# A change to a kernel

A Trainium2 kernel in Tile. Each change is traced through the code before it is run; then its result is given, and at the end why.

## The inputs

From the reference program:

~~~python
D_MODEL = 1024
BATCH = 1
SEQ = 512
DEPTH = 2
HEAD_DIM = 64
A_Q_HEADS = 8
A_KV_HEADS = 2
A_GROUP = A_Q_HEADS // A_KV_HEADS
A_WINDOW = 128
A_BLOCK = 128
B_HEADS = 8
GRID_W = 64
NA_KH = 8
NA_KW = 16
RET_HEADS = 8
RET_DK = D_MODEL // RET_HEADS
RET_DV = 2 * D_MODEL // RET_HEADS
RET_CHUNK = 128
D_FF = 4 * D_MODEL
N_EVEN = (DEPTH + 1) // 2
N_ODD = DEPTH // 2
EVEN_SPLITS = (A_Q_HEADS * HEAD_DIM, A_KV_HEADS * HEAD_DIM, A_KV_HEADS * HEAD_DIM,
               B_HEADS * HEAD_DIM, B_HEADS * HEAD_DIM, B_HEADS * HEAD_DIM)
EVEN_IN = sum(EVEN_SPLITS)
EVEN_MIX = (A_Q_HEADS + B_HEADS) * HEAD_DIM
ODD_SPLITS = (RET_HEADS * RET_DK, RET_HEADS * RET_DK, RET_HEADS * RET_DV, RET_HEADS * RET_DV)
ODD_IN = sum(ODD_SPLITS)
ODD_MIX = RET_HEADS * RET_DV
RMS_EPS = 1e-6
GN_EPS = 1e-5
kernel_name = 'hybrid_swa_natten_retention_encoder'
_drawn_inputs = setup_inputs
def setup_inputs(seed: int = 0) -> dict:
    key = jax.random.key(seed)
    ks = jax.random.split(key, 20)
    f32 = jnp.float32
    def nrm(k, shape, scale):
        return jax.random.normal(k, shape, f32) * scale
    def gain(k, shape):
        return 1.0 + 0.02 * jax.random.normal(k, shape, f32)
    hr = jnp.arange(RET_HEADS, dtype=f32)
    gamma = 1.0 - 2.0 ** (-5.0 - hr)
    base_logit = jnp.log(gamma) - jnp.log1p(-gamma)
    return {
        'x': nrm(ks[0], (BATCH, SEQ, D_MODEL), 1.0),
        'attn_norm_e': gain(ks[1], (N_EVEN, D_MODEL)),
        'w_in_e': nrm(ks[2], (N_EVEN, D_MODEL, EVEN_IN), D_MODEL ** -0.5),
        'q_norm_a': gain(ks[3], (N_EVEN, HEAD_DIM)),
        'k_norm_a': gain(ks[4], (N_EVEN, HEAD_DIM)),
        'sink_a': nrm(ks[5], (N_EVEN, A_Q_HEADS), 0.5),
        'q_norm_b': gain(ks[6], (N_EVEN, HEAD_DIM)),
        'k_norm_b': gain(ks[7], (N_EVEN, HEAD_DIM)),
        'rpb_b': nrm(ks[8], (N_EVEN, B_HEADS, 2 * NA_KH - 1, 2 * NA_KW - 1), 0.02),
        'w_out_e': nrm(ks[9], (N_EVEN, EVEN_MIX, D_MODEL), EVEN_MIX ** -0.5),
        'ret_norm_o': gain(ks[10], (N_ODD, D_MODEL)),
        'w_in_o': nrm(ks[11], (N_ODD, D_MODEL, ODD_IN), D_MODEL ** -0.5),
        'decay_fwd_o': base_logit[None] + nrm(ks[12], (N_ODD, RET_HEADS), 0.05),
        'decay_bwd_o': base_logit[None] + nrm(ks[13], (N_ODD, RET_HEADS), 0.05),
        'ret_gn_o': gain(ks[14], (N_ODD, ODD_MIX)),
        'w_out_o': nrm(ks[15], (N_ODD, ODD_MIX, D_MODEL), ODD_MIX ** -0.5),
        'mlp_norm': gain(ks[16], (DEPTH, D_MODEL)),
        'w_mlp_in': nrm(ks[17], (DEPTH, D_MODEL, D_FF), D_MODEL ** -0.5),
        'w_mlp_out': nrm(ks[18], (DEPTH, D_FF, D_MODEL), D_FF ** -0.5),
    }
def setup_inputs(seed=0):
    import zlib
    import numpy as np
    out = dict(_drawn_inputs(seed))
    spreads = {}
    factors = {'attn_norm_e': 6.672,
     'q_norm_a': 8.0,
     'k_norm_a': 8.0,
     'sink_a': 8.0,
     'q_norm_b': 8.0,
     'k_norm_b': 8.0,
     'rpb_b': 8.0,
     'ret_norm_o': 3.334,
     'ret_gn_o': 22.415,
     'mlp_norm': 7.427}
    for name, (base, spread) in spreads.items():
        noise = np.random.default_rng([zlib.crc32(name.encode()), seed]).standard_normal(out[name].shape)
        drawn = base * np.exp(spread * noise) if base else spread * noise
        out[name] = __import__('jax').numpy.asarray(drawn.astype(out[name].dtype))
    for name, factor in factors.items():
        out[name] = (out[name] * factor).astype(out[name].dtype)
    return out
~~~

## The kernel

This version passes the check below. Parts that the changes do not touch are left out, as marked.

~~~python
from contextlib import ExitStack
import numpy as np
import concourse.bass as bass
import concourse.tile as tile
from concourse import mybir
from concourse._compat import with_exitstack
F32 = mybir.dt.float32
F32R = mybir.dt.float32r
AF = mybir.ActivationFunctionType
ALU = mybir.AluOpType
PSUM = bass.MemoryType.PSUM
DRAM = bass.MemoryType.DRAM
P = 128
S = 512
D = 1024
KT = D // P
DFF = 4096
NB = S // P
HD = 64
RMS_EPS = 1e-6
GN_EPS = 1e-5
BIG = 1e30
V_ATTN, V_RET, V_MLP, V_GN, V_QA, V_KA, V_QB, V_KB = 0, 8, 16, 32, 48, 49, 50, 51
N_VEC = 52
# ... lines 25 to 43 left out
):
# ... lines 45 to 47 left out
    V = nc.vector
    G = nc.gpsimd
    consts = ctx.enter_context(tc.tile_pool(name="consts", bufs=1))
    resid = ctx.enter_context(tc.tile_pool(name="resid", bufs=1))
    wpool = ctx.enter_context(tc.tile_pool(name="wpool", bufs=2))
    stat = ctx.enter_context(tc.tile_pool(name="stat", bufs=1))
    psum = ctx.enter_context(tc.tile_pool(name="psum", bufs=1, space=PSUM))
    dram = ctx.enter_context(tc.tile_pool(name="dram", bufs=1, space=DRAM))
    def acc():
        return psum.tile([P, 512], F32, tag="acc", bufs=4, name="acc")
    def aux():
        return psum.tile([P, 512], F32, tag="aux", bufs=4, name="aux")
    ident = consts.tile([P, P], F32, name="ident")
    nc.scalar.dma_start(ident, ident_d)
    ones_r = consts.tile([P, P], F32R, name="ones_r")
    V.memset(ones_r[:].bitcast(F32), 1.0)
    gv = consts.tile([P, N_VEC], F32, name="gv")
    nc.scalar.dma_start(gv, vecs)
    hb = consts.tile([P, 24], F32, name="hb")
    nc.gpsimd.dma_start(hb, heads.partition_broadcast(P))
    idle = aux()
    for _ in range(8):
        mm(idle[:, :P], ones_r, ones_r, start=True, stop=True)
    isl = consts.tile([P, 8], F32, name="isl")
    for h in range(8):
        G.memset(isl[:, h : h + 1], 2.0 ** (h + 1))
    gq = consts.tile([P, 2], F32, name="gq")
    V.tensor_scalar(gq[:, 0:1], gv[:, V_QA : V_QA + 1], -0.125, None, op0=ALU.mult)
    V.tensor_scalar(gq[:, 1:2], gv[:, V_QB : V_QB + 1], -0.125, None, op0=ALU.mult)
    nsink = consts.tile([P, 8], F32, name="nsink")
    V.tensor_scalar(nsink, hb[:, 0:8], -1.0, None, op0=ALU.mult)
    rstd_c = consts.tile([P, 8], F32, name="rstd_c")
    consts.tile([P, 80], F32, name="filler")
    def after(ins, before):
        tc.add_manual_dep(
            ins,
            before.name,
            mybir.DependencyInfo(mybir.DependencyClass.NoSync, mybir.DependencyReason.DATA),
            reason="issue order",
        )
    def rsqrt_small(dst, v, n, pool):
        l = pool.tile([P, n], F32, tag=f"rq_l{n}", bufs=2, name="rq_l")
        act(l, v, AF.Ln)
        r0 = pool.tile([P, n], F32, tag=f"rq_r{n}", bufs=2, name="rq_r")
        act(r0, l, AF.Exp, scale=-0.5)
        t = pool.tile([P, n], F32, tag=f"rq_t{n}", bufs=2, name="rq_t")
        V.tensor_tensor(t, v, r0, op=ALU.mult)
        V.tensor_tensor(t, t, r0, op=ALU.mult)
        V.scalar_tensor_tensor(t, t, 3.0, r0, op0=ALU.subtract, op1=ALU.mult)
        V.tensor_scalar(dst, t, -0.5, None, op0=ALU.mult)
    LOAD = -1.0
    turn = [0]
    def load_w(srcs, kc, ahead=60, pieces=1, behind=None):
        raw = wpool.tile([P, 1024], F32, tag="wraw", bufs=3, name="wraw")
# ... lines 102 to 117 left out
        hi = wpool.tile([P, 1024], F32R, tag="whi", bufs=2, name="whi")
        lo = wpool.tile([P, 1024], F32R, tag="wlo", bufs=2, name="wlo")
# ... lines 120 to 137 left out
        return hv, lv
    def proj_a(w, r0, nk, c0, xs, evac):
        ps = [acc(), acc()]
        chunks = {}
        def weights(kb):
            if kb not in chunks:
                rows = slice(r0 + kb * P, r0 + min(kb + 4, nk) * P)
                chunks[kb] = load_w([w[rows, c0 : c0 + 256]], 4)
            return chunks[kb]
# ... lines 147 to 153 left out
        for m in range(2):
            evac(m, ps[m])
    def proj_b_items(srcs, ncols, xs, evac):
        ps, chunk = [], {}
        kc = 1024 // 512
        items = []
        def load(kb):
            chunk[kb] = load_w([s[kb * P : (kb + kc) * P, :] for s in srcs], kc, 20)
        def piece(kb, t):
# ... lines 163 to 179 left out
        return items
    def proj_a_items(w, r0, nk, c0, xs, evac):
        ps, chunk = [], {}
        items = []
        def load(kb):
            rows = slice(r0 + kb * P, r0 + min(kb + 4, nk) * P)
            chunk[kb] = load_w([w[rows, c0 : c0 + 256]], 4, 20)
# ... lines 187 to 203 left out
        return items
    def proj_b(srcs, ncols, xs, evac, pre=None, post=None, mid=None):
        ps = [acc() for _ in range(NB)]
        first = None
        kc = 1024 // 512
        def products(kb, k, t, hi, lo):
            xh, xl = xs[kb + k]
            lh = xh[:, t * P : (t + 1) * P]
            ll = xl[:, t * P : (t + 1) * P]
            o = ps[t][:, :ncols]
            mm(o, lh, hi[:, k, :ncols], start=kb + k == 0, stop=False)
            mm(o, lh, lo[:, k, :ncols], start=False, stop=False)
            mm(o, ll, hi[:, k, :ncols], start=False, stop=kb + k == KT - 1)
# ... lines 217 to 242 left out
    xT = [resid.tile([P, S], F32, tag=f"xT{d}", name=f"xT{d}") for d in range(KT)]
    def new_xg():
        return [
            (
                resid.tile([P, S], F32R, tag=f"xh{d}", name=f"xh{d}"),
                resid.tile([P, S], F32R, tag=f"xl{d}", name=f"xl{d}"),
            )
            for d in range(KT)
        ]
    def split_gain(dst, src, gain):
        h, l = dst
        return (
            act(h, src, AF.Copy, scale=gain),
            V.scalar_tensor_tensor(l, src, gain, h.bitcast(F32), op0=ALU.mult, op1=ALU.subtract),
        )
    class Norm:
        def __init__(self, vec):
            self.vec = vec
            self.xg = new_xg()
            self.sum = stat.tile([P, S], F32, tag="sqsum", name="sqsum")
            self.n = 0
        def add(self, d):
            split_gain(self.xg[d], xT[d], gv[:, self.vec + d : self.vec + d + 1])
            if self.n == 0:
                act(self.sum, xT[d], AF.Square)
            else:
                sq = stat.tile([P, S], F32, tag="sq", bufs=2, name="sq")
                act(sq, xT[d], AF.Square)
                (G if self.vec == V_MLP else V).tensor_tensor(self.sum, self.sum, sq, op=ALU.add)
            self.n += 1
        def rows(self):
            pb = aux()
            h = stat.tile([P, S], F32R, tag="rstd_b", name="sum_h")
            l = stat.tile([P, S], F32R, tag="sq", bufs=2, name="sum_l")
# ... lines 277 to 280 left out
            v = stat.tile([P, S], F32, tag="sq", bufs=2, name="nv")
            V.tensor_scalar(v, pb, 1.0 / D, RMS_EPS, op0=ALU.mult, op1=ALU.add)
            r = stat.tile([P, S], F32, tag="rstd_b", name="rstd_b")
            t = stat.tile([P, S], F32, tag="sq", bufs=2, name="nt")
# ... lines 285 to 291 left out
    def cols(row):
        pc = aux()
        for t in range(NB):
            nc.tensor.transpose(
                pc[:, 2 * t : 2 * t + 2], row[0:2, t * P : (t + 1) * P], ident[0:2, 0:2]
            )
        V.tensor_copy(rstd_c, pc[:, 0:8])
        return rstd_c
    def even_mixer(next_norm):
        es = ExitStack()
        pool = es.enter_context(tc.tile_pool(name="even", bufs=1))
        tiny = es.enter_context(tc.tile_pool(name="even_tiny", bufs=1))
        xg = new_xg()
        scr_v = [dram.tile([S, P], F32, name=f"scr_v{i}") for i in range(4)]
        def qk_unit(dtype=F32R):
            return pool.tile([P, 2, S], dtype, tag="qk", bufs=10, name="qk")
# ... lines 308 to 336 left out
        def keep_x(d0):
            nc.scalar.copy(xT[d0], held[d0])
            V.tensor_copy(xT[d0 + 1], held[d0 + 1])
        mixa_f = pool.tile([P, 4, S], F32, name="mixa_f")
        rstd = tiny.tile([P, NB], F32, name="rstd")
        def token_norms():
            ssq = tiny.tile([P, 4, NB], F32, name="ssq")
# ... lines 344 to 357 left out
            v = tiny.tile([P, NB], F32, name="ssv")
            V.tensor_scalar(v, ssq[:, 0], 1.0 / D, RMS_EPS, op0=ALU.mult, op1=ALU.add)
            rsqrt_small(rstd, v, NB, tiny)
        dist = pool.tile([P, 384], F32, name="dist")
        mask = pool.tile([P, 768], F32, name="mask")
        marks = []
        class HeadNorm:
            def __init__(self, raw, dsts, extra=None):
                self.raw, self.dsts, self.extra = raw, dsts, extra
                self.nh = sum(2 if lo is None else 1 for _, _, lo, _ in dsts)
                self.qn = {}
                self.ss = tiny.tile([P, NB, 6], F32, tag="ss", bufs=2, name="ss")
            def add(self, t):
                nh = self.nh
                sq = pool.tile([P, 8, HD], F32, tag="qn", bufs=3, name="qsq")
                r3 = self.raw[:, t, : nh * HD].rearrange("p (h d) -> p h d", h=nh)
                act(sq[:, :nh], r3, AF.Square)
                V.tensor_reduce(
                    self.ss[:, t, :nh], sq[:, :nh], axis=mybir.AxisListType.X, op=ALU.add
                )
            def finish(self, order):
                nh, extra = self.nh, self.extra
                self.rs = tiny.tile([P, NB, nh], F32, tag=f"rs{nh}", bufs=2, name="rs")
                v = tiny.tile([P, NB, nh], F32, tag=f"sv{nh}", bufs=2, name="sv")
# ... lines 382 to 391 left out
            def scale(self, j):
                h = sum(2 if d[2] is None else 1 for d in self.dsts[:j])
                n = 2 if self.dsts[j][2] is None else 1
                qn = pool.tile([P, 8, HD], F32, tag="qn", bufs=3, name="qn")
# ... lines 396 to 437 left out
        def raw_tile():
            return pool.tile([P, NB, 384], F32, tag="raw", bufs=1, name="raw")
        def v_split(h, l, raw, eng=V):
            nc.scalar.copy(h, raw)
            eng.tensor_tensor(l, raw, h.bitcast(F32), op=ALU.subtract)
        k_a = (qk_unit(), qk_unit())
        q_a = [qk_unit() for _ in range(4)]
        va = pool.tile([P, NB, 2, 2, HD], F32R, name="va")
        gqa, gka = gq[:, 0:1], gv[:, V_KA : V_KA + 1]
        gqb, gkb = gq[:, 1:2], gv[:, V_KB : V_KB + 1]
        def head_dsts(g, unit, nb):
            return [(g, unit, None, nb)]
        def key_dsts(g, unit, nb):
            return [(g, unit[0][:, e], unit[1][:, e], nb) for e in range(2)]
# ... lines 452 to 454 left out
        def ev_a0(t, ps):
# ... lines 456 to 467 left out
            )
        def store_v(i, raw, t):
            scr = scr_v[i][:].rearrange("(b r c) f -> r b c f", b=8, r=8)
            for r in range(2):
                nc.sync.dma_start(scr[2 * t + r], raw[r * HD : (r + 1) * HD, t, 256:384])
# ... lines 473 to 478 left out
        def ev_a1(t, ps):
            marks.append(
                act(raw_a1[:, t], ps[:, :384], AF.Copy, scale=rstd[:, t : t + 1]).ins
            )
            store_v(0, raw_a1, t)
            norm_a1.add(t)
            if t == NB - 1:
                places["a1"] = norm_a1.finish(range(2))
        def scores(ps, bias, scale, init, nm, sm, dst):
            V.tensor_tensor_reduce(
                out=dst,
                in0=ps,
                in1=bias,
                op0=ALU.add,
                op1=ALU.min,
                scale=scale,
                scalar=init,
                accum_out=nm,
            )
            act(dst, dst, AF.Exp, bias=nm, scale=-1.0, accum_out=sm)
        def small(tag):
            return tiny.tile([P, 4], F32, tag=tag, bufs=4, name=tag)
        def normalise(p, r, i):
            if i % 2:
                act(p, p, AF.Copy, scale=r)
            else:
                V.tensor_scalar(p, p, r, None, op0=ALU.mult)
        def p_tile():
            return pool.tile([P, 384], F32, tag="p", bufs=8, name="p")
        def pt_split(pt, n):
            h = pool.tile([P, 512], F32R, tag="pth", bufs=3, name="pth")
            l = pool.tile([P, 512], F32R, tag="ptl", bufs=3, name="ptl")
            nc.scalar.copy(h[:, :n], pt[:, :n])
            V.tensor_tensor(l[:, :n], pt[:, :n], h[:, :n].bitcast(F32), op=ALU.subtract)
            return h, l
        def pv_mm(o, v, ph, pl, start, stop, chain=None):
            v = v.rearrange("p a d -> p (a d)")
            a = mm(o, v, ph, start=start, stop=False, skip_group_check=True)
            b = mm(o, v, pl, start=False, stop=stop, skip_group_check=True)
            if chain is not None:
                for i in (a, b):
                    if chain:
                        after(i.ins, chain[-1])
                    chain.append(i.ins)
        def o_sum(dst, e, lo, hi):
            nc.scalar.copy(dst, lo if e == 0 else hi)
            V.tensor_tensor(dst, hi if e == 0 else lo, dst, op=ALU.add)
        class Window:
            def __init__(self, kv, n):
                self.kv, self.n = kv, n
                self.k0, self.k1 = max(n - 1, 0), min(n + 2, NB)
            def prepare(self):
                pass
            def front(self):
# ... lines 533 to 591 left out
        KEYS = (slice(0, 192), slice(64, 320), slice(192, 448), slice(320, 512))
        BIAS = ((0, 0), (1, 0), (1, 0), (2, 64))
        edges = {}
        for hl in range(2):
            for n in (0, 3):
                edges[hl, n] = pool.tile([P, 256], F32, name=f"edge{hl}{n}")
                G.memset(edges[hl, n], 0.0)
        class Pair:
            def __init__(self, i):
                self.i = i
# ... lines 602 to 604 left out
                def ev(t, ps):
                    if t == 0:
                        self.raw = raw_tile()
                        self.q, self.k = qk_unit(), (qk_unit(), qk_unit())
                        dsts = head_dsts(gqb, self.q, 4) + key_dsts(gkb, self.k, 8)
                        self.norm = HeadNorm(self.raw, dsts)
                    act(self.raw[:, t, :n], ps[:, :n], AF.Copy, scale=rstd[:, t : t + 1])
                    if i < 3:
                        store_v(i + 1, self.raw, t)
                    self.norm.add(t)
                    if t == NB - 1:
                        places[i] = self.norm.finish(range(3))
                cols = (768 + c, 1280 + c, 1920 + c)[: n // P]
                return proj_b_items([w_in_e[:, b : b + P] for b in cols], n, xg, ev)
            def load(self):
                i = self.i
                self.v = pool.tile([P, 4, 2, 2, HD], F32R, tag="v", bufs=2, name="v")
                vp = stat.tile([P, S], F32, tag="rstd_b", name="vp")
                vu = vp[:].rearrange("p (b f) -> p b f", f=P)
                scr = scr_v[i]
                nc.sync.dma_start(
                    vu[:, 0:3], scr[HD : 7 * HD, :].rearrange("(b p) f -> p b f", p=P)
                )
                nc.sync.dma_start(vu[:HD, 3], scr[7 * HD :, :])
                nc.sync.dma_start(vu[HD:, 3], scr[:HD, :])
                vv = self.v[:].rearrange("p b h a d -> p (b h) a d")
                v_split(vv[:, :, 0], vv[:, :, 1], vp[:].rearrange("p (x d) -> p x d", d=HD), G)
                self.rpb = pool.tile([P, 8, 112], F32, tag="rpbt", bufs=2, name="rpbt")
                for k in range(8):
                    src = bass.AP(
                        tensor=rpb.tensor,
                        offset=rpb.offset + k * 512 + i * 128,
                        ap=[[512, 8], [1, 16], [1, 112]],
                    )
                    with tc.issue_after(marks[-1]):
                        nc.scalar.dma_start(self.rpb[:, k], src)
                self.mixf = stat.tile([P, S], F32, tag="sq", bufs=2, name="mixf")
        class Head:
            def __init__(self, pair, hl):
                self.pair, self.hl = pair, hl
            def prepare(self):
                hl = self.hl
                if hl == 0:
                    self.pair.load()
                rv = self.pair.rpb[:, ::-1, hl * 64 : hl * 64 + 48][:, :, ::-1]
                self.bias = []
                for m0, j, b0, b1 in ((16, 0, 0, 3), (8, 1, 0, 4), (0, 2, 1, 4)):
                    nb = pool.tile([P, 256], F32, tag="nb", bufs=5, name="nb")
                    G.tensor_tensor(
                        nb[:].rearrange("p (b k c) -> p b k c", b=4, k=8)[:, b0:b1],
                        mask[:, j * 256 : (j + 1) * 256].rearrange(
                            "p (b k c) -> p b k c", b=4, k=8
                        )[:, b0:b1],
                        rv[:, :, m0 + 8 * b0 : m0 + 8 * b1].rearrange(
                            "p k (b c) -> p b k c", b=b1 - b0
                        ),
                        op=ALU.subtract,
                    )
                    self.bias.append(nb)
# ... lines 664 to 723 left out
        def ev_add(d0, final):
            def ev(m, ps):
                d = d0 + m
                V.tensor_tensor(xT[d], xT[d], ps, op=ALU.add)
                if final:
                    next_norm().add(d)
            return ev
        pairs = [Pair(i) for i in range(4)]
        mix = []
        waiting, ready = [], set(range(4))
        def split_window():
            mix.extend(new_xg())
            for k in range(4):
                v_split(mix[k][0], mix[k][1], mixa_f[:, k, :], V)
            for i in waiting:
                split_pair(i)
        def split_pair(i):
            if mix:
                v_split(mix[4 + i][0], mix[4 + i][1], pairs[i].mixf)
                ready.add(4 + i)
            else:
                waiting.append(i)
        placed = {}
        def scale_item(key, j):
            return (0.0, lambda: places[key][j][0]())
        def place_item(key, j):
            def f():
                places[key][j][1]()
                placed[key] = placed.get(key, 0) + 1
            return (0.43, f)
        def insert(items, key, n, at, step, lead):
            for j in range(n):
                items.insert(min(at - lead, len(items)), scale_item(key, j))
                at += 1
                items.insert(min(at, len(items)), place_item(key, j))
                at += step + 1
            return items
        place_at = ((7, 1, 6), (8, 1, 4), (9, 2, 5), (7, 1, 5), (9, 1, 6), (10, 2, 5))
# ... lines 762 to 778 left out
        def pump(us):
            sent[0] += us
            while fill and sent[0] > 0:
                if len(fill[0]) > 2 and fill[0][2] not in ready:
                    break
                cost, f = fill.pop(0)[:2]
                f()
                sent[0] -= max(cost, 0.0)
        def advance(it):
            return next(it, "end") != "end"
# ... lines 789 to 793 left out
        fronts, backs = [], []
        step = 0
        while step < len(units) * 6 or backs:
            i, j = step // 6, step % 6
            if j == 0 and i < len(units):
                key, n = needs[i]
                while placed.get(key, 0) < n or (i == 4 and placed.get("a1", 0) < 2):
                    sent[0] = 0.0
                    pump(0.1)
                if i == 0:
                    sent[0] = 0.0
                if i + 1 < len(units):
                    units[i + 1].prepare()
                fronts.append(units[i].front())
            rate = rates[min(i, len(units))]
            fronts = [f for f in fronts if advance(f)]
            pump(rate)
            i, j = (step - 6) // 6, (step - 6) % 6
            if j == 0 and 0 <= i < len(units):
                backs.append((i, units[i].back()))
            for b in list(backs):
                if not advance(b[1]):
                    backs.remove(b)
                    if b[0] >= 9 and b[0] % 2 == 1:
                        split_pair((b[0] - 9) // 2)
            pump(rate)
            step += 1
        sent[0] = 0.0
        pump(1e9)
        for d in range(0, KT, 2):
            proj_a(w_out_e, 6 * P, 2, d * P, mix[6:], ev_add(d, True))
        es.close()
    def store(w, hid, pool):
        rows = {}
        def turn(kb):
            t = kb // 2
            for half in range(2):
                pt = aux()
                for j in range(4):
                    nc.tensor.transpose(
                        pt[:, j * P : (j + 1) * P],
                        xT[4 * half + j][:, t * P : (t + 1) * P],
                        ident,
                    )
                r = resid.tile([P, S], F32, tag=f"xh{2 * t + half}", name="rows")
                nc.scalar.copy(r, pt)
                rows[t, half] = r
        for half in range(2):
            def ev(t, ps):
                o = pool.tile([P, S], F32, tag="s", bufs=5, name="o")
                n = 256 if (t, half) == (NB - 1, 1) else 512
                for c in range(0, 512, n):
                    V.tensor_tensor(
                        o[:, c : c + n], ps[:, c : c + n], rows[t, half][:, c : c + n], op=ALU.add
                    )
                    (nc.scalar if c else nc.sync).dma_start(
                        out[t * P : (t + 1) * P, half * 512 + c : half * 512 + c + n],
                        o[:, c : c + n],
                    )
            proj_b(
                [w[:, half * 512 : (half + 1) * 512]],
                512,
                hid,
                ev,
                post=None if half else turn,
            )
    class Seven:
        BLOCKS = ("A11", "A12", "S2", "S1", "S3", "S4", "A22")
        INPUTS = ("B11", "B21", "U2", "U1", "T3", "B22", "T4")
        def __init__(self, pool, w, norm):
            self.pool, self.w, self.norm = pool, w, norm
            self.raw, self.parts = {}, {}
            self.queue = []
            self.ins = {}
        def combine(self, i):
            pool, norm = self.pool, self.norm
            y = []
            for m in range(2):
                d = 2 * i + m
                t = pool.tile([P, S], F32, tag="s", bufs=5, name="y")
                act(t, xT[d], AF.Copy, scale=gv[:, norm.vec + d : norm.vec + d + 1])
                y.append(t)
            b11, b12 = y[0][:, :256], y[0][:, 256:]
            b21, b22 = y[1][:, :256], y[1][:, 256:]
            c = pool.tile([P, 4, 256], F32, tag="ssum", bufs=5, name="c")
            V.tensor_tensor(c[:, 0], b11, b12, op=ALU.subtract)
            V.scalar_tensor_tensor(c[:, 1], c[:, 0], -1.0, b22, op0=ALU.mult, op1=ALU.subtract)
            V.tensor_tensor(c[:, 2], b22, b12, op=ALU.subtract)
            V.scalar_tensor_tensor(c[:, 3], c[:, 1], -1.0, b21, op0=ALU.mult, op1=ALU.subtract)
            h = pool.tile([P, 4, 256], F32R, tag=f"uh{i}", name="uh")
            l = pool.tile([P, 4, 256], F32R, tag=f"ul{i}", name="ul")
            nc.scalar.copy(h, c)
            V.tensor_tensor(l, c, h[:].bitcast(F32), op=ALU.subtract)
            (xh0, xl0), (xh1, xl1) = norm.xg[2 * i], norm.xg[2 * i + 1]
            self.ins[i] = {
                "B11": (xh0[:, :256], xl0[:, :256]),
                "B21": (xh1[:, :256], xl1[:, :256]),
                "B22": (xh1[:, 256:], xl1[:, 256:]),
                "U1": (h[:, 0], l[:, 0]),
                "U2": (h[:, 1], l[:, 1]),
                "T3": (h[:, 2], l[:, 2]),
                "T4": (h[:, 3], l[:, 3]),
            }
        def source(self, u, name):
            i, j = int(name[1]) - 1, int(name[2]) - 1
            c0 = u * 512 + i * 256
            v = self.w[:, c0 : c0 + 256].rearrange("(m j p) c -> j p m c", j=2, p=P)
            return v[j]
        def load(self, u, names=("S1", "S3", "A11", "A12", "A22")):
            r = self.raw.setdefault(u, {})
            for name in names:
                tag = "ssum" if name[0] == "S" else "sraw"
                r[name] = self.pool.tile(
                    [P, 4, 256], F32, tag=tag, bufs=5 if tag == "ssum" else 3, name=tag
                )
                if name[0] == "S":
                    nc.sync.dma_start(r[name], self.source(u, "A21"))
                    second = self.source(u, "A22" if name == "S1" else "A11")
                    G.dma_start(r[name], second, accum_op=ALU.add)
                else:
                    nc.sync.dma_start(r[name], self.source(u, name))
        def split(self, u, j):
            name, r = self.BLOCKS[j], self.raw[u]
            if name == "S2":
                r[name] = self.pool.tile([P, 4, 256], F32, tag="ssum", bufs=5, name="ssum")
                V.tensor_tensor(r[name], r["S1"], r["A11"], op=ALU.add)
            if name == "S4":
                r[name] = r["S2"]
                V.tensor_tensor(r[name], r["S2"], r["A12"], op=ALU.add)
            pool, x = (wpool, "w") if j in (2, 4, 6) else (self.pool, "s")
            h, l = (
                pool.tile([P, 1024], F32R, tag=x + y, bufs=2, name=x + y)[:].rearrange(
                    "p (k c) -> p k c", k=4
                )
                for y in ("hi", "lo")
            )
            nc.scalar.copy(h, r[name])
            V.tensor_tensor(l, r[name], h.bitcast(F32), op=ALU.subtract)
            self.parts[u, j] = (h, l)
        def prepare(self, n):
            for _ in range(n):
                if self.queue:
                    self.split(*self.queue.pop(0))
        def product(self, u, j, ps, start):
            h, l = self.parts.pop((u, j))
            for m in range(2):
                o = ps[:, m * 256 : (m + 1) * 256]
                cs = slice(m * P, (m + 1) * P)
                for i in range(4):
                    bh, bl = self.ins[i][self.INPUTS[j]]
                    first = start and m == 0 and i == 0
                    mm(o, h[:, i, cs], bh, start=first, stop=False, skip_group_check=True)
                    mm(o, h[:, i, cs], bl, start=False, stop=False, skip_group_check=True)
                    mm(o, l[:, i, cs], bh, start=False, stop=i == 3, skip_group_check=True)
        def run(self, u, evac):
            pool = self.pool
            def keep(ps):
                s = pool.tile([P, S], F32, tag="s", bufs=5, name="s")
                nc.scalar.copy(s, ps)
                return s
            def add(s, ps):
                V.tensor_tensor(s, s, ps, op=ALU.add)
                return s
            def load(*names):
                if u < 7:
                    self.load(u + 1, names)
            a, b, c = acc(), aux(), acc()
            self.prepare(1)
            load("S1")
            self.product(u, 0, a, True)
            s1 = keep(a)
            self.prepare(1)
            load("S3")
            self.product(u, 1, b, True)
            evac(0, 0, add(s1, b), 1)
            self.prepare(1)
            load("A11")
            self.product(u, 2, a, False)
            s2 = keep(a)
            self.prepare(1)
            self.product(u, 3, c, True)
            s5 = keep(c)
            self.prepare(1)
            load("A12")
            self.product(u, 4, a, False)
            evac(1, 1, add(s5, keep(a)), -1)
            self.prepare(1)
            self.product(u, 5, c, False)
            evac(0, 1, add(s2, c), 1)
            self.prepare(1)
            load("A22")
            self.product(u, 6, a, False)
            evac(1, 0, a, -1)
    def mlp(layer, norm, on_final, last=False):
        with tc.tile_pool(name=f"mlp{layer}", bufs=1) as pool:
            rb = None
            seven = Seven(pool, w1[layer], norm)
            seven.queue = [(u, j) for u in range(2, 8) for j in range(7)]
            def tmp():
                return pool.tile([P, S], F32, tag="s", bufs=5, name="s")
            for q in range(4):
                blocks = [
                    [
                        pool.tile([P, 2, S], F32R, tag=f"h{x}{k}", name=f"h{x}")
# ... lines 998 to 1002 left out
                for c in range(2):
                    u = 2 * q + c
                    if u < 2:
                        for c2 in range(2):
                            def ev(m, ps):
# ... lines 1008 to 1013 left out
                                )
                                act(t, t, AF.Square)
                                nc.scalar.copy(h[:, m], t)
                                V.tensor_tensor(
                                    l[:, m], t, h[:, m].bitcast(F32), op=ALU.subtract
                                )
                            proj_a(w1[layer], 0, 8, u * 512 + c2 * 256, norm.xg, ev)
                            seven.combine(2 * u + c2)
                            if (u, c2) == (0, 1):
                                seven.load(2, ("A11", "A12"))
                            if (u, c2) == (1, 0):
                                seven.load(2, ("S1", "S3"))
                                seven.prepare(2)
                        if u == 1:
                            seven.load(2, ("A22",))
                        continue
                    def evac(fb, half, ps, sign):
                        hs = slice(half * 256, (half + 1) * 256)
                        h, l = (x[:, :, hs] for x in blocks[2 * c + fb])
                        t = ps if sign > 0 or half else tmp()
                        two = lambda v: v[:].rearrange("p (m t) -> p m t", m=2)
                        V.scalar_tensor_tensor(
                            two(t),
                            two(ps),
                            0.0,
                            rb[:, hs].unsqueeze(1).to_broadcast([P, 2, 256]),
                            op0=ALU.max if sign > 0 else ALU.min,
                            op1=ALU.mult,
                        )
                        act(t, t, AF.Square)
                        nc.scalar.copy(h, two(t))
                        V.tensor_tensor(l, two(t), h.bitcast(F32), op=ALU.subtract)
                    seven.run(u, evac)
                if q == 3 and last:
                    store(w2[layer, 3072:4096], hid, pool)
                    continue
                for d0 in range(0, KT, 2):
                    def ev2(m, ps):
                        d = d0 + m
                        V.tensor_tensor(xT[d], xT[d], ps, op=ALU.add)
                        if q == 3:
                            on_final(d)
                    proj_a(w2[layer], q * 1024, 8, d0 * P, hid, ev2)
    def odd_mixer(norm, next_norm):
        es = ExitStack()
        pool = es.enter_context(tc.tile_pool(name="odd", bufs=1))
        tiny = es.enter_context(tc.tile_pool(name="odd_tiny", bufs=1))
        dx = hb[:, 8:24]
        n = 16
        lg = tiny.tile([P, n], F32, name="lg")
        u = tiny.tile([P, n], F32, name="ls_u")
        s2 = tiny.tile([P, n], F32, name="ls_s2")
        pl = tiny.tile([P, n], F32, name="ls_p")
        V.tensor_scalar(u, dx, -1.0, None, op0=ALU.mult)
        V.tensor_tensor(u, u, dx, op=ALU.min)
        act(u, u, AF.Exp)
        V.tensor_scalar(s2, u, 2.0, None, op0=ALU.add)
        V.reciprocal(s2, s2)
        V.tensor_tensor(u, u, s2, op=ALU.mult)
        V.tensor_tensor(s2, u, u, op=ALU.mult)
        V.tensor_scalar(pl, s2, 1.0 / 17, 1.0 / 15, op0=ALU.mult, op1=ALU.add)
        for c in (13, 11, 9, 7, 5, 3, 1):
            V.tensor_tensor(pl, pl, s2, op=ALU.mult)
            V.tensor_scalar(pl, pl, 1.0 / c, None, op0=ALU.add)
        V.tensor_tensor(pl, pl, u, op=ALU.mult)
        V.tensor_scalar(u, dx, 0.0, None, op0=ALU.min)
        V.scalar_tensor_tensor(lg, pl, -2.0, u, op0=ALU.mult, op1=ALU.add)
        nlb = tiny.tile([P, 8], F32, name="nlb")
        V.tensor_scalar(nlb, lg[:, 8:16], -1.0, None, op0=ALU.mult)
        gn = tiny.tile([P, 16], F32, name="gn")
        V.tensor_scalar(gn, gv[:, V_GN : V_GN + 16], -1.0 / 512, None, op0=ALU.mult)
        gn_eps = tiny.tile([P, 1], F32, name="gn_eps")
        G.memset(gn_eps, GN_EPS)
        delta = pool.tile([P, 896], F32, name="delta")
# ... lines 1088 to 1090 left out
        def half(tag, bufs):
            return pool.tile([P, S], F32R, tag=tag, bufs=bufs, name=tag)
        def split(src, tag, bufs):
            h = half(tag + "h", bufs)
            l = half(tag + "l", bufs)
            nc.scalar.copy(h, src)
            V.tensor_tensor(l, src, h.bitcast(F32), op=ALU.subtract)
            return h, l
        def tmp(bufs=3):
            return pool.tile([P, S], F32, tag="tmp", bufs=bufs, name="tmp")
        table = {"load": [], "exp": [], "silu": []}
        def load_exp_set():
            load = nc.scalar.preload_act_table_set("natural_log_exp_and_others").ins
            for before in table["silu"]:
                after(load, before)
            table["load"], table["exp"], table["silu"] = [load], [], []
        def exp_set(b):
            for load in table["load"]:
                after(b.ins, load)
            table["exp"].append(b.ins)
        def silu_set(b):
            for before in table["exp"]:
                after(b.ins, before)
            table["silu"].append(b.ins)
        class Quarter:
            def __init__(self, qt):
                self.qt = qt
            def project(self):
                qt = self.qt
                self.q, self.k, self.v = [None] * 2, [None] * 2, [None] * NB
                def ev_q(m, ps):
                    nonlocal rb
                    rb = rb or norm.rows()
                    t = tmp()
                    V.tensor_tensor(t, ps, rb, op=ALU.mult)
                    self.q[m] = split(t, "q", 3)
                def ev_k(m, ps):
                    t = tmp()
                    V.scalar_tensor_tensor(
                        t, ps, float(np.float32(P**-0.5)), rb, op0=ALU.mult, op1=ALU.mult
                    )
                    self.k[m] = split(t, "k", 3)
                def ev_v(t, ps):
                    nonlocal rc
                    rc = rc or cols(rb)
                    r = pool.tile([P, S], F32, tag="vr", bufs=1, name="vr")
                    sm = tiny.tile([P, 2], F32, tag="vsum", bufs=2, name="vsum")
                    for h in range(2):
                        c = slice(h * 256, (h + 1) * 256)
                        act(
                            r[:, c],
                            ps[:, c],
# ... lines 1143 to 1147 left out
                    for h in range(2):
                        c = slice(h * 256, (h + 1) * 256)
                        V.tensor_scalar(r[:, c], r[:, c], sm[:, h : h + 1], None, op0=ALU.subtract)
                    self.v[t] = split(r, "v", 5)
                proj_a(w_in_o, 0, 8, qt * 256, xg, ev_q)
                if qt == 0:
# ... lines 1154 to 1157 left out
            def retain(self):
                self.o, self.r, self.sq = {}, {}, {}
                if self.qt:
                    load_exp_set()
            def head(self, hl):
                h = 2 * self.qt + hl
                strip = pool.tile([P, 896], F32, tag="strip", bufs=2, name="strip")
# ... lines 1165 to 1182 left out
                for dv in range(2):
# ... lines 1184 to 1190 left out
                    of = pool.tile([P, S], F32, tag="of", bufs=4, name="of")
                    nc.scalar.copy(of, o)
                    self.o[hl, dv] = of
                    s = pool.tile([P, S], F32, tag="gsq", bufs=3, name="gsq")
# ... lines 1195 to 1199 left out
            def stats(self, hl):
# ... lines 1201 to 1207 left out
                r = pool.tile([P, S], F32, tag="gr", bufs=2, name="gr")
# ... lines 1209 to 1215 left out
            def gate(self, cs=(0, 1)):
                if 0 in cs:
                    self.z = [None] * 4
                for c in cs:
                    def ev_g(m, ps):
# ... lines 1221 to 1224 left out
                        gt = pool.tile([P, S], F32, tag="gt", bufs=2, name="gt")
# ... lines 1226 to 1235 left out
            def output(self, a=0, b=KT):
                for d0 in range(a, b, 2):
                    def ev_o(m, ps):
                        d = d0 + m
                        V.tensor_tensor(xT[d], xT[d], ps, op=ALU.add)
                        if self.qt == 3:
                            next_norm().add(d)
                    proj_a(w_out_o, self.qt * 512, 4, d0 * P, self.z, ev_o)
# ... lines 1244 to 1262 left out
    def lazy(name, vec):
        def get():
            if name not in norms:
                norms[name] = Norm(vec)
            return norms[name]
        return get
# ... lines 1269 to 1272 left out
    mlp(1, n_mlp1(), None, last=True)
# ... lines 1274 to 1278 left out
    parts = []
# ... lines 1280 to 1289 left out
def kernel(**inputs):
# ... lines 1291 to 1295 left out
    two = lambda v: np.concatenate([v.reshape(1, HD)] * 2, axis=1)
# ... lines 1297 to 1331 left out
    arrays, args = {}, []
    for name, v in ins:
        v = np.ascontiguousarray(v)
        arrays[f"in_{name}_dram"] = v
        args.append(
            nc.dram_tensor(
# ... lines 1338 to 1340 left out
    args.append(nc.dram_tensor("out_0_dram", (S, D), F32, kind="ExternalOutput").ap())
# ... lines 1342 to 1346 left out
~~~

## The check

Each version is built for the chip and then run in the instruction-level simulator with its race detector on. The run must end, and the outputs must be finite and agree with the reference within bounds. A version can fail by a data race, a semaphore race, a deadlock, NaN or inf, wrong values, a read of memory that it has not written, or a refusal by the build. The simulator fills memory that was never written with NaN and refuses most reads of bytes that still belong to an earlier tile. Tile gives a tile its slot at its first write; tiles of one tag take their slots in the order in which the code first writes them, while other ready work may be reordered; a deadlock over slots is found when the kernel is built.

## Change 1, to the kernel above

~~~diff
--- before.py
+++ after.py
@@ -863,7 +863,7 @@
         def __init__(self, pool, w, norm):
             self.pool, self.w, self.norm = pool, w, norm
             self.raw, self.parts = {}, {}
-            self.queue = []
+            self.ready, self.last = [], []
             self.ins = {}
         def combine(self, i):
             pool, norm = self.pool, self.norm
@@ -912,14 +912,15 @@
                     G.dma_start(r[name], second, accum_op=ALU.add)
                 else:
                     nc.sync.dma_start(r[name], self.source(u, name))
-        def split(self, u, j):
-            name, r = self.BLOCKS[j], self.raw[u]
+        def total(self, u, name):
+            r = self.raw[u]
             if name == "S2":
                 r[name] = self.pool.tile([P, 4, 256], F32, tag="ssum", bufs=5, name="ssum")
                 V.tensor_tensor(r[name], r["S1"], r["A11"], op=ALU.add)
-            if name == "S4":
+            else:
                 r[name] = r["S2"]
                 V.tensor_tensor(r[name], r["S2"], r["A12"], op=ALU.add)
+        def high(self, u, j):
             pool, x = (wpool, "w") if j in (2, 4, 6) else (self.pool, "s")
             h, l = (
                 pool.tile([P, 1024], F32R, tag=x + y, bufs=2, name=x + y)[:].rearrange(
@@ -927,13 +928,11 @@
                 )
                 for y in ("hi", "lo")
             )
-            nc.scalar.copy(h, r[name])
-            V.tensor_tensor(l, r[name], h.bitcast(F32), op=ALU.subtract)
+            nc.scalar.copy(h, self.raw[u][self.BLOCKS[j]])
             self.parts[u, j] = (h, l)
-        def prepare(self, n):
-            for _ in range(n):
-                if self.queue:
-                    self.split(*self.queue.pop(0))
+        def low(self, u, j):
+            h, l = self.parts[u, j]
+            V.tensor_tensor(l, self.raw[u][self.BLOCKS[j]], h.bitcast(F32), op=ALU.subtract)
         def product(self, u, j, ps, start):
             h, l = self.parts.pop((u, j))
             for m in range(2):
@@ -945,8 +944,8 @@
                     mm(o, h[:, i, cs], bh, start=first, stop=False, skip_group_check=True)
                     mm(o, h[:, i, cs], bl, start=False, stop=False, skip_group_check=True)
                     mm(o, l[:, i, cs], bh, start=False, stop=i == 3, skip_group_check=True)
-        def run(self, u, evac):
-            pool = self.pool
+        def run(self, u, evac, more):
+            pool, ready, last = self.pool, self.ready, self.last
             def keep(ps):
                 s = pool.tile([P, S], F32, tag="s", bufs=5, name="s")
                 nc.scalar.copy(s, ps)
@@ -954,41 +953,76 @@
             def add(s, ps):
                 V.tensor_tensor(s, s, ps, op=ALU.add)
                 return s
-            def load(*names):
-                if u < 7:
-                    self.load(u + 1, names)
+            def lows():
+                while ready:
+                    ready.pop(0)()
+            def result(*args):
+                high, low = evac(*args)
+                high()
+                ready.append(low)
+            def ahead(j, low):
+                v, i = (u, j) if j < 7 else (u + 1, j - 7)
+                if v < 8:
+                    (self.low if low else self.high)(v, i)
+            def load(v, name):
+                if v < 8:
+                    self.load(v, (name,))
             a, b, c = acc(), aux(), acc()
-            self.prepare(1)
-            load("S1")
             self.product(u, 0, a, True)
+            load(u + 1, "A11")
+            ahead(2, False)
+            lows()
+            for step in last:
+                step()
+            last.clear()
+            ahead(2, True)
+            self.product(u, 1, b, True)
             s1 = keep(a)
-            self.prepare(1)
-            load("S3")
-            self.product(u, 1, b, True)
-            evac(0, 0, add(s1, b), 1)
-            self.prepare(1)
-            load("A11")
+            ahead(3, False)
+            lows()
+            self.total(u, "S4")
+            ahead(3, True)
             self.product(u, 2, a, False)
+            load(u + 1, "A12")
+            ahead(4, False)
+            t = add(s1, b)
+            result(0, 0, t, 1)
+            ahead(4, True)
+            self.product(u, 3, c, True)
             s2 = keep(a)
-            self.prepare(1)
-            self.product(u, 3, c, True)
+            ahead(5, False)
+            lows()
+            ahead(5, True)
+            self.product(u, 4, a, False)
             s5 = keep(c)
-            self.prepare(1)
-            load("A12")
-            self.product(u, 4, a, False)
-            evac(1, 1, add(s5, keep(a)), -1)
-            self.prepare(1)
+            load(u + 2, "S1")
+            load(u + 2, "S3")
+            ahead(6, False)
+            ahead(6, True)
             self.product(u, 5, c, False)
-            evac(0, 1, add(s2, c), 1)
-            self.prepare(1)
-            load("A22")
+            s3 = keep(a)
+            load(u + 1, "A22")
+            ahead(7, False)
+            t = add(s5, s3)
+            result(1, 1, t, -1)
+            ahead(7, True)
+            if u < 7:
+                self.total(u + 1, "S2")
             self.product(u, 6, a, False)
-            evac(1, 0, a, -1)
+            ahead(8, False)
+            lows()
+            t = add(s2, c)
+            result(0, 1, t, 1)
+            ahead(8, True)
+            last.append(lambda: result(1, 0, a, -1))
+            if not more:
+                lows()
+                last.pop()()
+                lows()
     def mlp(layer, norm, on_final, last=False):
         with tc.tile_pool(name=f"mlp{layer}", bufs=1) as pool:
             rb = None
             seven = Seven(pool, w1[layer], norm)
-            seven.queue = [(u, j) for u in range(2, 8) for j in range(7)]
             def tmp():
                 return pool.tile([P, S], F32, tag="s", bufs=5, name="s")
             for q in range(4):
@@ -1023,11 +1057,15 @@
                                 seven.load(2, ("A11", "A12"))
                             if (u, c2) == (1, 0):
                                 seven.load(2, ("S1", "S3"))
-                                seven.prepare(2)
+                                for j in range(2):
+                                    seven.high(2, j)
+                                    seven.low(2, j)
                         if u == 1:
                             seven.load(2, ("A22",))
+                            seven.total(2, "S2")
+                            seven.load(3, ("S1", "S3"))
                         continue
-                    def evac(fb, half, ps, sign):
+                    def evac(fb, half, ps, sign, c=c):
                         hs = slice(half * 256, (half + 1) * 256)
                         h, l = (x[:, :, hs] for x in blocks[2 * c + fb])
                         t = ps if sign > 0 or half else tmp()
@@ -1040,10 +1078,16 @@
                             op0=ALU.max if sign > 0 else ALU.min,
                             op1=ALU.mult,
                         )
-                        act(t, t, AF.Square)
-                        nc.scalar.copy(h, two(t))
-                        V.tensor_tensor(l, two(t), h.bitcast(F32), op=ALU.subtract)
-                    seven.run(u, evac)
+                        def high():
+                            act(t, t, AF.Square)
+                            nc.scalar.copy(h, two(t))
+                        def low():
+                            V.tensor_tensor(l, two(t), h.bitcast(F32), op=ALU.subtract)
+                        return high, low
+                    with tc.manual_schedule(
+                        engines={mybir.EngineType.DVE, mybir.EngineType.Activation}
+                    ):
+                        seven.run(u, evac, c == 0)
                 if q == 3 and last:
                     store(w2[layer, 3072:4096], hid, pool)
                     continue
~~~

### Trace

1. Hunks in order.
 - `__init__`: `queue` becomes the lists `ready` and `last`.
 - `split` becomes `total` (S2/S4 sums, tag `ssum`, 5 slots), `high` (tags `shi`/`slo`, `whi`/`wlo`, 2 slots each, ScalarE copy) and `low` (VectorE subtraction). `prepare` goes.
 - `run(u, evac, more)`: reordered loads (`ssum` 5, `sraw` 3), splits, `keep` tiles (tag `s`, 5), banks `a`, `c` (tag `acc`, 4) and `b` (`aux`). The last evacuation is carried through `last` into the next run.
 - `mlp`: u=1 splits (2,0) and (2,1), then forms S2 and loads S1, S3 of u=3. `evac` returns `high, low`. Runs sit in `tc.manual_schedule` for two engines.

2. Names. `total(u,"S2")` needs `raw[u]["S1"]` and `["A11"]`. For u=2, A11 and A12 are loaded at (0,1), S1 and S3 at (1,0), and `total(2,"S2")` follows. For u=3, S1 and S3 come from `seven.load(3, ("S1", "S3"))`, and A11 from `load(u + 1, "A11")` in run 2, before `self.total(u + 1, "S2")`. For u=4, S1 and S3 come from `load(u + 2, ...)` in run 2. In run 6, `load(8, ...)` is stopped by `if v < 8`, while S1 and S3 of 7 came from run 5. In run 7, `ahead(7)` and `ahead(8)` give v=8 and do nothing, and `if u < 7` stops the total. All names exist.

3. Parts. `product(2,0)` and `(2,1)` pop what the u=1 loop stored. `ahead(2)` precedes product 2, `ahead(3)` product 3, `ahead(4)` product 4, `ahead(5)` product 5, `ahead(6)` product 6. `ahead(7)` and `ahead(8)` store (u+1,0) and (u+1,1). Each has both its `False` and `True` call before the product that pops it.

4. Does S4 overwrite S2 too early? `r[name] = r["S2"]` adds A12 in place after `ahead(2, False)` and `ahead(2, True)`, so both readers of S2 are traced earlier and the write is ordered behind them. `ahead(5)` then reads `raw[u]["S4"]`, the sum S2 + A12, as before. This order is right.

5. `ssum`, 5 slots, in code order: c0, c1, c2, S1_2, S3_2, c3, S2_2, S1_3, S3_3. c3 reuses c0's slot, S2_2 c1's, S1_3 c2's, S3_3 c3's; the c tiles' last reads are in their own `combine`. Live then: five. In run 2, S1_4 needs one: S1_2's last readers are `total(2,"S2")` and `ahead(3, True)`, both earlier in code than the load after product 4. S3_4 needs S3_2, last read in `ahead(4, True)`, also earlier. S2_3 needs S2_2/S4_2, last read in `ahead(5, True)`, before `total(u + 1, "S2")`. Middle run 4 repeats this with S1_6, S3_6, S2_5. No tile waits for a read that is later in code.

6. `sraw`, 3 slots: A11_2, A12_2, A22_2. A11_3 comes in run 2 after the last reads of A11_2 (`low(2,0)`, `total(2,"S2")`). A12_3 follows `total(u, "S4")`, the last reader of A12_2. A22_3 follows `ahead(6, True)`. In run 3, A11_4 follows `ahead(7, ...)` and S2_3 of run 2. These turn over cleanly.

7. `shi`/`slo`, 2 slots: order 0, 1, 3, 5, 0', 1'. Block 3 needs block 0's slot, and product 0 is traced earlier. Block 5 needs block 1's: product 1 is earlier. 0' needs block 3's: product 3 is earlier. 1' needs block 5's: product 5 is earlier. `whi`/`wlo`: blocks 2, 4, 6; block 6 takes block 2's slot after product 2. Each `lo` tile is first written in `low`, in the same order. The body of `load_w`, which shares `whi`/`wlo`, is partly left out; its tiles lie outside the runs in code order.

8. Are the PSUM snapshots still those of the sums? `a`: product 0, `s1 = keep(a)`, product 2, `s2 = keep(a)` (before product 4), product 4, `s3 = keep(a)` (before product 6), product 6. `c`: product 3, `s5 = keep(c)` (before product 5), product 5, then `add(s2, c)`. `b`: product 1, then `add(s1, b)`. Each read is traced between the same two writes as before, so the values are the same and the tracked write-after-read dependency holds the next product back. The Trainium skill's PSUM page makes two engines on the same bank × quadrant at once an error that the hardware does not arbitrate; products 1, 3 and 5 use another bank than the snapshot beside them, and same-bank pairs are tracked accesses of one tile.

9. Clearing: `start` is true for products 0, 1 and 3, and `first` only at m=0, i=0. The PSUM page says that this clears the whole bank's bits, so m=1 overwrites its own columns and later products accumulate. Nothing here changed.

10. Does the delayed `lambda: result(1, 0, a, -1)` pick up the wrong bank or block? `a`, `evac` and `result` belong to that call of `run`; `c=c` fixes the block index. `blocks` is looked up late, but the carry goes only from c=0 to c=1 of one q, and with `more` false the tail calls `lows()`, `last.pop()()`, `lows()` before `hid` is consumed by w2 or `store`. The suspicion falls.

11. `acc`, 4 slots: in run 3, a(2) is still held when product 0 writes a(3). c(2) was last read in run 2. c(3) comes after a(2)'s evacuation. At most three are live; the next `proj_a` takes two after the drain.

12. Tag `s`, 5 slots: s1, s2, s5, s3, then the delayed `tmp`. s1's `low` runs in the `lows()` before `ahead(5, True)`; s5's in the `lows()` after `ahead(8, False)`; s3 ends at `add(s5, s3)`. s2's `low` runs in the next run's first `lows()`, directly before `tmp` is written, and `tmp`'s in the second. s1' finds s1's slot free. At the tail, `lows()` on both sides retires everything.

13. `low` of an evacuation reads `two(t)` and `h`, whose writers are in `high()`. `result` calls `high()` before appending `low`, so both are written. s2 and s5 are not rewritten in between.

14. Could fixing the VectorE and ScalarE orders make a cycle? Steps 5 to 12 show the waits that they follow, for data or slot, pointing to something earlier in code, so code order on both engines is likely a feasible order. TensorE, sync and GpSimd wait only on earlier code too. The operands are as before: `scalar_tensor_tensor` on `a` has one PSUM input, and loads keep their engines; GpSimd touches no PSUM.

15. `tc.manual_schedule` is a builder call whose semantics no printed line defines; the verdict does not rest on guessing against it. `mybir.EngineType` is called on the module already imported.

16. Weighing: no fault was found on any path. The riskiest access is the carried evacuation of `a` in the next run, closed by `lows()` before `for step in last` and by the drain under `if not more`. Second is the five-slot `ssum` turnover, closed by `ahead(3, True)` and `ahead(4, True)` before the loads for u+2. The forecast is that this version builds, ends and agrees with the reference.

Verdict before the run: it passes the check (chance of passing: 88 in 100).

### Result

The version passed the check. It also gave the right result on a Trainium2 chip.

## Why change 1 passed

A near version read memory that it had not written, or went out of bounds:

~~~text
RuntimeError: Attempt to read data for sbuf tensor hh_3627 (id: 609) accessed memory that's potentially conflicting with
  - hh_2978 (line 1031, id: 508)
~~~

From that version to this one:

~~~diff
--- before.py
+++ after.py
@@ -1066,5 +1066,5 @@
                             seven.load(3, ("S1", "S3"))
                         continue
-                    def evac(fb, half, ps, sign):
+                    def evac(fb, half, ps, sign, c=c):
                         hs = slice(half * 256, (half + 1) * 256)
                         h, l = (x[:, :, hs] for x in blocks[2 * c + fb])
~~~

It could most easily have broken at the evacuation carried from one run into the next: `last.append(lambda: result(1, 0, a, -1))` is called inside the next `run`, when the loop variable `c` of `mlp` has already moved from 0 to 1. Python closures read a loop variable when they are called, so an unbound `c` would make `blocks[2 * c + fb]` pick block 3 instead of block 1 for `fb` = 1. The default in `def evac(fb, half, ps, sign, c=c):` fixes `c` when the function is defined and keeps the delayed call on block 1.

The near version lacks only that default. There the carried call writes the half that belongs to block 1 into block 3, so the first half of block 1 is not written in that q. Its error is a read of `hh_3627` that conflicts with the earlier tile `hh_2978`: the read covers bytes of an `hh` tile that still belong to an older tile. That these are block 1 of a later q and its predecessor under the same tag is likely; the message gives no block number. The rule comes from the code's closure binding and from the message. The carry never crosses a q, because `if not more:` drains `last`, so the late lookup of `blocks` is safe.

The trace in hindsight. Step 10 decided it: it asked whether the delayed lambda picks the wrong block and closed that with `c=c`, which is exactly what the near version lacks.

Step 12 holds: with `more` true, the next run's first `lows()` runs s2's `low`, then the carried `result` writes `tmp`, and `low` of `tmp` runs in the second `lows()`, as the step states; so its count stands. 

Step 7 rested on the left-out `load_w` and step 15 left `tc.manual_schedule` open. The result settles that the build accepts it and finds no deadlock, and the chip run gave the right result.

To carry over. When a change delays a call made by a closure defined in a loop into a later iteration, check each loop variable it reads: it must be bound at definition, as `c=c` does, or unchanged until the call.
